# A change to a kernel

A Trainium2 kernel in Tile. Each change is traced through the code before it is run; then its result is given, and at the end why.

## The inputs

From the reference program:

~~~python
D_MODEL = 1024
BATCH = 1
SEQ = 512
DEPTH = 2
HEAD_DIM = 64
N_HEADS_DSWA = 8
DSWA_GROUPS = ((128, 1), (512, 4), (2048, 16))
N_HEADS_DIFF = 4
DIFF_VDIM = 2 * HEAD_DIM
WIDTH_DSWA = N_HEADS_DSWA * HEAD_DIM
WIDTH_DIFF = N_HEADS_DIFF * DIFF_VDIM
MIX_WIDTH = WIDTH_DSWA + WIDTH_DIFF
IN_SPLITS = (WIDTH_DSWA,) * 4 + (WIDTH_DIFF,) * 4
IN_COLS = sum(IN_SPLITS)
ROPE_THETA = 500000.0
ROPE_DIM = HEAD_DIM // 4
PLE_DIM = 256
Q_BLOCK = 128
RMS_EPS = 1e-6
SUBLN_EPS = 1e-5
kernel_name = "hymba_dswa_diffattn_ple"
_drawn_inputs = setup_inputs
def setup_inputs(seed: int = 0) -> dict:
    key = jax.random.key(seed)
    ks = jax.random.split(key, 16)
    f32 = jnp.float32
    nrm = lambda k, shape, scale: jax.random.normal(k, shape, f32) * scale
    return {
        "x": nrm(ks[0], (BATCH, SEQ, D_MODEL), 1.0),
        "p": nrm(ks[1], (DEPTH, BATCH, SEQ, PLE_DIM), 1.0),
        "attn_norm_gain": 1.0 + nrm(ks[2], (DEPTH, D_MODEL), 0.02),
        "w_in": nrm(ks[3], (DEPTH, D_MODEL, IN_COLS), D_MODEL ** -0.5),
        "w_out": nrm(ks[4], (DEPTH, MIX_WIDTH, D_MODEL), MIX_WIDTH ** -0.5),
        "lambda_q1": nrm(ks[5], (DEPTH, HEAD_DIM), 0.1),
        "lambda_k1": nrm(ks[6], (DEPTH, HEAD_DIM), 0.1),
        "lambda_q2": nrm(ks[7], (DEPTH, HEAD_DIM), 0.1),
        "lambda_k2": nrm(ks[8], (DEPTH, HEAD_DIM), 0.1),
        "subln_gain": 1.0 + nrm(ks[9], (DEPTH, DIFF_VDIM), 0.02),
        "ple_norm_gain": 1.0 + nrm(ks[10], (DEPTH, D_MODEL), 0.02),
        "w_ple_gate": nrm(ks[11], (DEPTH, D_MODEL, D_MODEL), D_MODEL ** -0.5),
        "w_ple": nrm(ks[12], (DEPTH, PLE_DIM, D_MODEL), 0.5 * PLE_DIM ** -0.5),
        "final_norm_gain": 1.0 + nrm(ks[13], (D_MODEL,), 0.02),
    }
def setup_inputs(seed=0):
    import zlib
    import numpy as np
    out = dict(_drawn_inputs(seed))
    spreads = {}
    factors = {'attn_norm_gain': 3.275,
     'subln_gain': 6.817,
     'ple_norm_gain': 8.0,
     'final_norm_gain': 2.745}
    for name, (base, spread) in spreads.items():
        noise = np.random.default_rng([zlib.crc32(name.encode()), seed]).standard_normal(out[name].shape)
        drawn = base * np.exp(spread * noise) if base else spread * noise
        out[name] = __import__('jax').numpy.asarray(drawn.astype(out[name].dtype))
    for name, factor in factors.items():
        out[name] = (out[name] * factor).astype(out[name].dtype)
    return out
~~~

## The kernel

This version passes the check below.

~~~python
import bisect
import math
import numpy as np
import concourse.bass as bass
from concourse import mybir
from concourse.masks import make_identity
F32 = mybir.dt.float32
F32R = mybir.dt.float32r
AF = mybir.ActivationFunctionType
OP = mybir.AluOpType
PSUM = bass.MemoryType.PSUM
DRAM = bass.MemoryType.DRAM
D = 1024
S = 512
DEPTH = 2
HD = 64
PLE = 256
T = S // 128
KB = D // 128
ROPE_THETA = 500000.0
ROPE_DIM = 16
NEG = -1.0e30
EPS = 1e-6
SUB_EPS = 1e-5
QOFF = [0, 128, 384, 768]
UNITS = 48
def const_tables():
    half = ROPE_DIM // 2
    inv = np.power(np.float32(ROPE_THETA),
                   -np.arange(half, dtype=np.float32) * np.float32(2.0 / ROPE_DIM)).astype(np.float32)
    ang = (np.arange(S, dtype=np.float32)[:, None] * inv[None, :]).astype(np.float32)
    cos, sin = np.cos(ang).T, np.sin(ang).T
    c = np.ones((128, S), np.float32)
    s = np.zeros((128, S), np.float32)
    for h in (0, 64):
        c[h:h + half] = cos
        c[h + half:h + ROPE_DIM] = cos
        s[h:h + half] = -sin
        s[h + half:h + ROPE_DIM] = sin
    r = np.arange(128)[:, None]
    k = np.arange(512)[None, :]
    dist = 384 + r - k
    mult = (((dist >= 0) & (dist <= 128)).astype(np.int64) + ((dist >= 0) & (dist % 4 == 0))
            + ((dist >= 0) & (dist % 16 == 0)))
    ma = np.where(mult > 0, 8.0 * np.log(np.maximum(mult, 1)), NEG).astype(np.float32)
    md = np.where(dist >= 0, 0.0, NEG).astype(np.float32)
    return np.ascontiguousarray(np.stack([c, s, ma, md], axis=1))
class Plan:
    def __init__(self):
        self.pieces, self.items = [], []
    def pe(self, t, us, f, *a):
        self.pieces.append((t, len(self.pieces), us, f, a))
    def at(self, t, us, f, *a):
        self.items.append((t, us, f, a))
    def run(self):
        clock, places, times, todo = 0.0, [], [], []
        for t, n, us, f, a in sorted(self.pieces, key=lambda x: x[:2]):
            todo.append((clock, 0, n, f, a))
            places.append(t)
            clock += us
            times.append(clock)
        for n, (t, us, f, a) in enumerate(self.items):
            i = bisect.bisect_right(places, t)
            todo.append(((times[i - 1] if i else 6.0 * t) + us, 1, n, f, a))
        for _, _, _, f, a in sorted(todo, key=lambda x: x[:3]):
            f(*a)
SEQ = ["vd", "d0", "d1", "va", "a0", "a1", "gd", "ga", "o0", "o1", "p0", "p1"]
QD = [7.6, 8.6, 9.6, 10.6, 11.6, 12.6, 13.6, 14.6]
QA = [19.6, 20.6, 21.6, 22.6, 23.6, 24.6, 25.6, 26.6]
LT, LP, LO = 1.5, 2.15, 1.1
PASSES = ((0, 0), (0, 1), (1, 0))
TO = [0, 512, 896, 1152]
def trunk(tc, x, p, attn_gain, w_in, w_out, lq1, lk1, lq2, lk2, subln, ple_gain, w_gate, w_ple,
          final_gain, tables, out):
    nc = tc.nc
    x2 = x.rearrange("b s d -> (b s) d")
    out2 = out.rearrange("b s d -> (b s) d")
    ACT, DVE, POOL, mm = nc.scalar, nc.vector, nc.gpsimd, nc.tensor.matmul
    with tc.tile_pool(name="sb", bufs=1) as sb, tc.tile_pool(name="ps", bufs=1, space=PSUM) as psp, \
            tc.tile_pool(name="dr", bufs=1, space=DRAM) as drp:
        XY = [sb.tile([128, 16 * 512], F32R, name=f"xy{i}") for i in range(2)]
        NPAIR = 5
        RING = sb.tile([128, NPAIR, 2, 2, 512], F32R, name="ring")
        NSTG = 3
        STG = sb.tile([128, NSTG, 2, 512], F32, name="stg")
        QK = sb.tile([128, 2, 5, 512], F32R, name="qk")
        NT = sb.tile([128, 3, 512], F32R, name="nt")
        FR = sb.tile([128, 12 * 512], F32, name="fr")
        PT = sb.tile([128, 2, 1280], F32R, name="pt")
        OF = sb.tile([128, 8, 512], F32, name="of")
        MISC = sb.tile([128, 3, 512], F32, name="misc")
        CT = sb.tile([128, 4, 512], F32, name="ct")
        IDT = sb.tile([128, 128], F32, name="idt")
        ST = sb.tile([128, 192], F32, name="st")
        hsave = drp.tile([S, D], F32, name="hsave")
        BANK = [psp.tile([128, 512], F32, name=f"b{i}") for i in range(8)]
        C, SN, MA, MD = (CT[:, i, :] for i in range(4))
        NHALF = ST[:, 0:4]
        LAM = [ST[:, 4 + l:5 + l] for l in range(DEPTH)]
        GSUB = [ST[:, 8 + l:9 + l] for l in range(DEPTH)]
        SS = ST[:, 16:32]
        RS = ST[:, 32:36]
        VAR = ST[:, 36:40]
        DST = ST[:, 40:56]
        HST = ST[:, 64:128]
        FRB = FR.rearrange("p (b n) -> p b n", n=512)
        def H(t, h):
            return FRB[:, 2 * t + h, :]
        def HT(t):
            return FR[:, 1024 * t:1024 * (t + 1)]
        def XN(t, h):
            return FRB[:, 8 + 2 * (t % 2) + h, :]
        PB = [FR[:, 1280 * i:1280 * (i + 1)] for i in range(3)]
        RT = [[FR[:, 3840 + 1024 * i + 512 * j:3840 + 1024 * i + 512 * (j + 1)] for j in range(2)]
              for i in range(2)]
        def UT(reg, lo, kb):
            return XY[reg][:, (8 * lo + kb) * 512:(8 * lo + kb + 1) * 512]
        def UT4(reg, lo, k0, t):
            v = XY[reg][:, (8 * lo + k0) * 512:(8 * lo + k0 + 4) * 512]
            return v.rearrange("p (k n) -> p k n", n=512)[:, :, t * 128:(t + 1) * 128]
        def VD(reg, j):
            return XY[reg][:, j * 1024:(j + 1) * 1024].rearrange("p (h s d) -> p h s d", h=4, s=2)
        def VA(reg, j):
            return XY[reg][:, 4096 + j * 1024:4096 + (j + 1) * 1024].rearrange(
                "p (h s d) -> p h s d", h=8, s=2)
        GN = [OF[:, 2 * i:2 * i + 2, :].rearrange("p a n -> p (a n)") for i in range(2)]
        PTF = OF[:, 4:6, :]
        TH = [OF[:, 6 + i, :] for i in range(2)]
        PLT = [PT[:, i, 0:1024].rearrange("p (k n) -> p k n", k=2) for i in range(2)]
        plan = Plan()
        at, pe = plan.at, plan.pe
        nbank = [0]
        def bank():
            nbank[0] += 1
            return BANK[2 + (nbank[0] - 1) % 6]
        def move(dst, src):
            nc.sync.dma_start(dst.bitcast(F32), src.bitcast(F32))
        loads = []
        def add_pair(t, us, src, hi, lo, eng):
            loads.append((t, us, src, hi, lo, eng))
        def stage(n):
            return OF[:, 4:6, :] if n == NSTG else STG[:, (n - (n > NSTG)) % NSTG]
        def emit_loads():
            order = sorted(range(len(loads)), key=lambda i: loads[i][:2])
            for n, i in enumerate(order):
                t, us, src, hi, lo, eng = loads[i]
                st = stage(n)
                def load(st=st, src=src):
                    nc.sync.dma_start(st, src)
                def high(st=st, hi=hi):
                    ACT.activation(hi, st, AF.Copy)
                def low(k, st=st, hi=hi, lo=lo, eng=eng):
                    eng[k].tensor_sub(lo[:, k], st[:, k], hi[:, k])
                if n <= NSTG:
                    at(-9.0, 0.1 * n, load)
                else:
                    prev = loads[order[n - NSTG - (n < 2 * NSTG + 1)]]
                    at(prev[0], prev[1] + 3.5, load)
                at(t, us, high)
                for k in range(2):
                    at(t, us + 1.0 + 0.5 * k, low, k)
        npair = [0]
        def chunk(s0, src, k0=0):
            slots = {}
            for r in range(4):
                slot = npair[0] % NPAIR
                npair[0] += 1
                row = (r + k0 // 2) % 4
                slots[row] = slot
                if s0 == 0:
                    t, us = -1.0, 1.4 + 1.5 * r
                    eng = [DVE, POOL]
                else:
                    t, us = (s0 - 1.5, 0.0) if r == 0 else (s0 - 1 + 0.25 * r, 0.1)
                    eng = [POOL, POOL] if r < 3 else [DVE, POOL]
                add_pair(t, us, src[row], RING[:, slot, 0], RING[:, slot, 1], eng)
            def w(lo, kb):
                return RING[:, slots[kb // 2], lo, kb % 2, :]
            return w
        nunit = [0]
        def unit(s, w, ureg, kind, idx, done, k0=0):
            o = BANK[nunit[0] % 2]
            nunit[0] += 1
            def part(i):
                kb = (i + k0) % KB
                for n, (ul, wl) in enumerate(PASSES):
                    if kind == "tok":
                        a, b = UT(ureg, ul, kb)[:, idx * 128:(idx + 1) * 128], w(wl, kb)
                    else:
                        a, b = w(wl, kb)[:, idx * 128:(idx + 1) * 128], UT(ureg, ul, kb)
                    mm(o, a, b, start=(i == 0 and n == 0), stop=(i == KB - 1 and n == 2))
            for i in range(KB):
                pe(s + i / 8, 0.648, part, i)
            done(s + 0.99, o)
        def sumsq(t, h, eng=ACT):
            acc = SS[:, 2 * t + h:2 * t + h + 1]
            if eng is ACT:
                ACT.activation(XN(t, h), H(t, h), AF.Square, scale=1.0 / 32, accum_out=acc)
            else:
                DVE.tensor_tensor_reduce(XN(t, h), H(t, h), H(t, h), scale=1.0 / D, scalar=0.0,
                                         op0=OP.mult, op1=OP.add, accum_out=acc)
        def rstd(t):
            DVE.tensor_scalar(VAR[:, t:t + 1], SS[:, 2 * t:2 * t + 1], SS[:, 2 * t + 1:2 * t + 2],
                              EPS, op0=OP.add, op1=OP.add)
            POOL.tensor_tensor(RS[:, t:t + 1], VAR[:, t:t + 1], NHALF[:, 0:1], op=OP.pow)
        def xn(t, h, gain):
            DVE.scalar_tensor_tensor(XN(t, h), H(t, h), RS[:, t:t + 1],
                                     gain[:, 512 * h:512 * (h + 1)], op0=OP.mult, op1=OP.mult)
        def norm_T(t0, us0, tt, t, gain, reg):
            at(t0, us0, rstd, t)
            for h in range(2):
                at(t0, us0 + 1.0 + 0.7 * h, xn, t, h, gain)
                b = {}
                def tr(h=h, b=b):
                    b[0] = bank()
                    for k in range(4):
                        nc.tensor.transpose(b[0][:, k * 128:(k + 1) * 128],
                                            XN(t, h)[:, k * 128:(k + 1) * 128], IDT)
                def hi(h=h, b=b):
                    ACT.activation(UT4(reg, 0, 4 * h, t), b[0].rearrange("p (k n) -> p k n", n=128), AF.Copy)
                def lo(h=h, b=b):
                    DVE.tensor_sub(UT4(reg, 1, 4 * h, t), b[0].rearrange("p (k n) -> p k n", n=128),
                                   UT4(reg, 0, 4 * h, t))
                pe(tt + 0.13 * h, 0.436, tr)
                at(tt + 0.13 * h, 0.1, hi)
                at(tt + 0.13 * h, 0.65, lo)
        def load_gain(i, src):
            nc.sync.dma_start(GN[i], src.partition_broadcast(128))
        GROW = MISC[0:1, 1:3, :].rearrange("p a n -> p (a n)")
        ONES = MISC[0:1, 0, 0:128]
        def setup():
            DVE.memset(NHALF, -0.5)
            ACT.activation(ST[:, 132:136], NHALF, AF.Exp)
            DVE.memset(ONES, 1.0)
            make_identity(nc, IDT)
        def load_x(t, h=None):
            cols = slice(0, D) if h is None else slice(512 * h, 512 * h + 512)
            nc.sync.dma_start(HT(t)[:, cols], x2[t * 128:(t + 1) * 128, cols])
        def first_gain():
            nc.sync.dma_start(GROW, attn_gain[0].unsqueeze(0))
        def gain_all():
            for h in range(2):
                b = bank()
                mm(b, ONES, GROW[:, 512 * h:512 * (h + 1)], start=True, stop=True)
                DVE.tensor_copy(GN[0][:, 512 * h:512 * (h + 1)], b)
        def load_tables(i):
            nc.sync.dma_start(CT[:, 2 * i:2 * i + 2, :], tables[:, 2 * i:2 * i + 2, :])
        LR = MISC[:, 0, :].rearrange("p (l a d) -> p l a d", l=DEPTH, a=4)
        def load_lambdas():
            for l in range(DEPTH):
                for a, v in enumerate((lq1, lk1, lq2, lk2)):
                    nc.sync.dma_start(LR[:, l, a, :], v[l].partition_broadcast(128))
                nc.sync.dma_start(GSUB[l], subln[l].rearrange("(p o) -> p o", o=1))
        def lambdas():
            tmp = ST[:, 128:132]
            for l in range(DEPTH):
                for c in range(2):
                    DVE.tensor_tensor_reduce(MISC[:, 1, 0:64], LR[:, l, 2 * c], LR[:, l, 2 * c + 1],
                                             scale=1.0, scalar=0.0, op0=OP.mult, op1=OP.add,
                                             accum_out=tmp[:, 2 * l + c:2 * l + c + 1])
            ACT.activation(tmp, tmp, AF.Exp)
            for l in range(DEPTH):
                li = 0.8 - 0.6 * math.exp(-0.3 * l)
                DVE.scalar_tensor_tensor(LAM[l], tmp[:, 2 * l + 1:2 * l + 2], -li,
                                         tmp[:, 2 * l:2 * l + 1], op0=OP.add, op1=OP.subtract)
                DVE.tensor_scalar(GSUB[l], GSUB[l], 0.5 * (1.0 - li), None, op0=OP.mult)
        at(-10, 0, setup)
        at(-10, 1, load_x, 0, 0)
        at(-10, 2, load_x, 0, 1)
        at(-10, 3, first_gain)
        for t in range(1, T):
            at(-8, t, load_x, t)
        at(0, 0.5, load_tables, 0)
        at(0, 0.6, load_tables, 1)
        at(0, 0.7, load_lambdas)
        at(3.5, 0, lambdas)
        pe(-2, 0, gain_all)
        pe(-0.95, 5.0, lambda: None)
        pe(-0.05, 1.5, lambda: None)
        for t in range(T):
            for h in range(2):
                at(t - 1, 0.1 * h, sumsq, t, h, (ACT, DVE)[h])
            norm_T(t - 1, 1.0, t - (0.3 if t else 0.9), t, GN[0], 0)
        nP = [0]
        nst = [0]
        def softmax_rows(b, pr, e, mask):
            r = {}
            buf = QK[:, pr % 2]
            q, k1, k2 = buf[:, e], buf[:, 2 + e], buf[:, 4]
            a = slice(64 * e, 64 * e + 64)
            def qk(i):
                if i == 0:
                    r["P"] = PB[nP[0] % 3]
                    nP[0] += 1
                    s = HST[:, 16 * (nst[0] % 4):16 * (nst[0] % 4) + 16]
                    nst[0] += 1
                    r["m"], r["d"], r["r"] = (s[:, 4 * j:4 * j + 4] for j in range(3))
                if i in (0, 2, 3):
                    r["b"] = bank()
                o = r["b"][:, 128:384] if i == 1 else r["b"][:, 0:(i + 1) * 128]
                r[i] = o
                n = (i + 1) * 128
                mm(o, q[:, i * 128:(i + 1) * 128], k1[:, 0:n], start=True, stop=False)
                mm(o, q[a, i * 128:(i + 1) * 128], k2[a, 0:n], start=False, stop=True)
            def pq(i):
                return r["P"][:, QOFF[i]:QOFF[i] + (i + 1) * 128]
            def mx(i):
                DVE.tensor_tensor_reduce(pq(i), r[i], mask[:, 512 - (i + 1) * 128:], scale=-0.125,
                                         scalar=3.0e38, op0=OP.add, op1=OP.min,
                                         accum_out=r["m"][:, i:i + 1])
            def ex(i):
                ACT.activation(pq(i), pq(i), AF.Exp, bias=r["m"][:, i:i + 1], scale=-1.0,
                               accum_out=r["d"][:, i:i + 1])
            def rec():
                DVE.reciprocal(r["r"], r["d"])
            for i in range(4):
                pe(b + (0.0, 0.01, 0.13, 0.26)[i], (0.11, 0.22, 0.33, 0.43)[i], qk, i)
                at(b + (0.01, 0.01, 0.13, 0.26)[i], 0.1 + 0.05 * i, mx, i)
                at(b + 0.26, (0.3, 0.7, 1.2, 1.8)[i], ex, i)
            at(b + 0.26, 2.6, rec)
            r["pq"] = pq
            return r
        def transposed(tb, r):
            bk = {}
            W, O = [512, 384, 384], [0, 512, 896]
            def tr(g):
                bk[g] = bank()
                c = 0
                for j in ((0,), (1,), (2, 3))[g]:
                    for i in range(j, 4):
                        nc.tensor.transpose(bk[g][:, c:c + 128], r["pq"](i)[:, j * 128:(j + 1) * 128], IDT)
                        c += 128
            def hi(g):
                ACT.activation(PT[:, 0, O[g]:O[g] + W[g]], bk[g][:, :W[g]], AF.Copy)
            def lo(g):
                DVE.tensor_sub(PT[:, 1, O[g]:O[g] + W[g]], bk[g][:, :W[g]], PT[:, 0, O[g]:O[g] + W[g]])
            for g in range(3):
                pe(tb + 0.13 * g, (0.436, 0.327, 0.327)[g], tr, g)
                at(tb + 0.13 * g, 0.1, hi, g)
                at(tb + 0.13 * g, 0.65, lo, g)
        def head_a(l, B, pr, e, vreg):
            b = B + QA[2 * pr + e]
            r = softmax_rows(b, pr, e, MA)
            def norm(i):
                DVE.tensor_scalar(r["pq"](i), r["pq"](i), r["r"][:, i:i + 1], 0.5, op0=OP.mult, op1=OP.mult)
            for i in range(4):
                at(b + 0.26, 2.7 + 0.25 * i, norm, i)
            transposed(b + LT, r)
            o = {}
            def pv(j):
                if j == 0:
                    o[0] = bank()
                v = VA(vreg, j)[:, 2 * pr + e].rearrange("p s d -> p (s d)")
                for lo in range(2):
                    mm(o[0][:, j * 128:], v, PT[:, lo, TO[j]:TO[j] + 512 - j * 128],
                       start=(j == 0 and lo == 0), stop=(j == 3 and lo == 1))
            def ev1():
                ACT.activation(MISC[0:64, e, :], o[0][64:128, :], AF.Copy)
            def ev2():
                DVE.tensor_add(OF[64 * e:64 * e + 64, pr, :], o[0][0:64, :], MISC[0:64, e, :])
            for j in range(4):
                pe(b + LP + 0.05 * j, (0.432, 0.324, 0.216, 0.216)[j], pv, j)
            at(b + LP + 0.15, 0.1, ev1)
            at(b + LP + 0.15, 0.65, ev2)
        def head_d(l, B, pr, vreg):
            r1 = softmax_rows(B + QD[2 * pr], pr, 0, MD)
            b = B + QD[2 * pr + 1]
            r2 = softmax_rows(b, pr, 1, MD)
            def lam():
                DVE.tensor_scalar(r2["r"], r2["r"], LAM[l], None, op0=OP.mult)
            def comb(i):
                DVE.tensor_scalar(r2["pq"](i), r2["pq"](i), r2["r"][:, i:i + 1], None, op0=OP.mult)
                DVE.scalar_tensor_tensor(r1["pq"](i), r1["pq"](i), r1["r"][:, i:i + 1], r2["pq"](i),
                                         op0=OP.mult, op1=OP.add)
            at(b + 0.26, 2.7, lam)
            for i in range(4):
                at(b + 0.26, 2.8 + 0.5 * i, comb, i)
            transposed(b + LT, r1)
            o = {}
            def pv(i):
                if i % 2 == 0:
                    o[i // 2] = bank()
                ob = o[i // 2][:, (i % 2) * 256:(i % 2) * 256 + 256]
                for j in range(i + 1):
                    v = VD(vreg, j)[:, pr].rearrange("p s d -> p (s d)")
                    for lo in range(2):
                        c = TO[j] + (i - j) * 128
                        mm(ob, PT[:, lo, c:c + 128], v, start=(j == 0 and lo == 0),
                           stop=(j == i and lo == 1))
            tmp = MISC[:, 0, :].rearrange("p (i d) -> p i d", i=4)
            ot = MISC[:, 1, :].rearrange("p (i d) -> p i d", i=4)
            jk = MISC[:, 2, 0:128]
            def half(g, s):
                return o[g].rearrange("p (i s d) -> p i s d", i=2, s=2)[:, :, s, :]
            def ev1(g):
                ACT.activation(tmp[:, 2 * g:2 * g + 2, :], half(g, 1), AF.Copy)
            def ev2(g):
                DVE.tensor_add(ot[:, 2 * g:2 * g + 2, :], half(g, 0), tmp[:, 2 * g:2 * g + 2, :])
            def sq(i):
                ACT.activation(jk, ot[:, i, :], AF.Square, accum_out=DST[:, i:i + 1])
            def rs():
                DVE.tensor_scalar(DST[:, 4:8], DST[:, 0:4], 1.0 / 128, SUB_EPS, op0=OP.mult, op1=OP.add)
                POOL.tensor_tensor(DST[:, 8:12], DST[:, 4:8], NHALF, op=OP.pow)
            def sc():
                DVE.tensor_mul(ot, ot, DST[:, 8:12].unsqueeze(2).to_broadcast([128, 4, 128]))
            def tr():
                o[2] = bank()
                for i in range(4):
                    nc.tensor.transpose(o[2][:, i * 128:(i + 1) * 128], ot[:, i, :], IDT)
            def ev3():
                ACT.activation(OF[:, 4 + pr, :], o[2], AF.Copy, scale=GSUB[l])
            for i in range(4):
                pe(b + LP + 0.07 * i, 0.218 * (i + 1), pv, i)
            for g in range(2):
                at(b + LP + 0.07 + 0.14 * g, 0.1, ev1, g)
                at(b + LP + 0.07 + 0.14 * g, 0.45, ev2, g)
            e = b + LP + 0.21
            for i in range(4):
                at(e, 0.8 + 0.3 * i, sq, i)
            at(e, 2.1, rs)
            at(e, 3.4, sc)
            pe(e + LO, 0.436, tr)
            at(e + LO, 0.1, ev3)
        SHUF = list(range(8, 16)) + list(range(8)) + list(range(16, 32))
        nrt = [0]
        def qk_done(pr, isk):
            def done(t, o):
                r = {}
                buf = QK[:, pr % 2]
                def rot1():
                    r[0] = RT[nrt[0] % 2]
                    nrt[0] += 1
                    DVE.stream_shuffle(r[0][1], o, SHUF)
                    DVE.tensor_mul(r[0][0], o, C)
                def rot2():
                    POOL.tensor_mul(r[0][1], r[0][1], SN)
                    POOL.tensor_add(r[0][0], r[0][0], r[0][1])
                def hi():
                    ACT.activation(NT[:, 2 * isk], r[0][0], AF.Copy)
                def lo():
                    DVE.tensor_sub(buf[:, 4] if isk else NT[:, 1], r[0][0], NT[:, 2 * isk])
                def place_hi():
                    for e in range(2):
                        src = NT[64 * e:64 * e + 64, 2 * isk]
                        move(buf[64 * e:64 * e + 64, 2 * isk + e], src)
                        if isk:
                            move(buf[64 - 64 * e:128 - 64 * e, 2 + e], src)
                def place_lo():
                    for e in range(2):
                        move(buf[64 - 64 * e:128 - 64 * e, e], NT[64 * e:64 * e + 64, 1])
                at(t, 0.05, rot1)
                at(t, 1.3, rot2)
                at(t, 3.9, hi)
                at(t, 4.4, place_hi)
                at(t, 4.4, lo)
                if not isk:
                    at(t, 5.0, place_lo)
            return done
        def v_done(view, nh):
            def done(t, o):
                src = o.rearrange("p (h d) -> p h d", h=nh)
                def hi():
                    ACT.activation(view[:, :, 0, :], src, AF.Copy)
                def lo():
                    DVE.tensor_sub(view[:, :, 1, :], src, view[:, :, 0, :])
                at(t, 0.05, hi)
                at(t, 0.6, lo)
            return done
        def gate_done(kb, ureg, lo_from):
            def done(t, o):
                sg = MISC[:, 2, :]
                def f():
                    ACT.activation(sg, o, AF.Tanh, scale=0.5)
                    DVE.scalar_tensor_tensor(sg, sg, 1.0, o, op0=OP.add, op1=OP.mult)
                def g():
                    DVE.tensor_mul(OF[:, kb, :], OF[:, kb, :], sg)
                def hi():
                    ACT.activation(UT(ureg, 0, kb), OF[:, kb, :], AF.Copy)
                def lo():
                    DVE.tensor_sub(UT(ureg, 1, kb), OF[:, kb, :], UT(ureg, 0, kb))
                at(t, 0.05, f)
                at(t, 1.3, g)
                at(t, 2.0, hi)
                at(max(t, lo_from + 0.1 * (kb % 4)), 2.5, lo)
            return done
        def wout_done(t, h):
            def done(s, o):
                def add():
                    DVE.tensor_add(H(t, h), H(t, h), o)
                at(s, 0.05, add)
                at(s, 0.7, sumsq, t, h)
            return done
        def ple_done(t, h, r):
            def done(s, o):
                th = TH[t % 2]
                def f():
                    ACT.activation(th, o, AF.Tanh, scale=0.5)
                    DVE.scalar_tensor_tensor(th, th, 1.0, r[0], op0=OP.add, op1=OP.mult)
                def g():
                    DVE.tensor_add(H(t, h), H(t, h), th)
                at(s, 0.05, f)
                at(s, 1.3, g)
                at(s, 1.9, sumsq, t, h)
            return done
        for l in range(DEPTH):
            B = UNITS * l
            X, Y = l % 2, 1 - l % 2
            wi = w_in[l]
            at_of = {name: B + 4 * i for i, name in enumerate(SEQ)}
            def qk_chunk(name, g):
                s0 = at_of[name]
                w = chunk(s0, wi[CHUNK[name]])
                for n, c in enumerate((0, 2, 1, 3)):
                    unit(s0 + n, w, X, "col", c, qk_done(2 * g + n // 2, n % 2))
            def v_chunk(name, view, nh):
                s0 = at_of[name]
                w = chunk(s0, wi[CHUNK[name]])
                for t in range(T):
                    unit(s0 + t, w, X, "tok", t, v_done(view(Y, t), nh))
            def g_chunk(name, kb0):
                s0 = at_of[name]
                w = chunk(s0, wi[CHUNK[name]])
                for i in range(4):
                    unit(s0 + i, w, X, "col", i, gate_done(kb0 + i, Y, B + QA[7] + LP + 0.2))
            def o_chunk(name, h):
                s0 = at_of[name]
                w = chunk(s0, w_out[l, h], 4)
                for t in range(T):
                    unit(s0 + t, w, Y, "tok", t, wout_done(t, h), 4)
                    if h:
                        norm_T(s0 + t + 0.99, 1.4, s0 + t + 2.2, t, GN[1], X)
            def p_chunk(name, h):
                s0 = at_of[name]
                w = chunk(s0, w_gate[l, h])
                for t in range(T):
                    r = {}
                    def ple_mm(t=t, r=r):
                        r[0] = bank()
                        n = 0
                        for kb in range(2):
                            for ul, wl in PASSES:
                                mm(r[0], PLT[ul][:, kb, t * 128:(t + 1) * 128], QK[:, h, 2 * wl + kb, :],
                                   start=(n == 0), stop=(n == 5))
                                n += 1
                    pe(s0 + t + 0.7, 1.296, ple_mm)
                    unit(s0 + t, w, X, "tok", t, ple_done(t, h, r))
                    e = s0 + t + 0.99
                    if h and l + 1 < DEPTH:
                        def save(t=t):
                            nc.sync.dma_start(hsave[t * 128:(t + 1) * 128, :], HT(t))
                        at(e, 2.0, save)
                        norm_T(e, 2.6, s0 + t + 2.4, t, GN[0], Y)
                    elif h:
                        def fin(t=t):
                            rstd(t)
                            for k in range(2):
                                xn(t, k, GN[0])
                                nc.sync.dma_start(out2[t * 128:(t + 1) * 128, 512 * k:512 * k + 512], XN(t, k))
                        at(e, 2.6, fin)
            for name in SEQ:
                if name == "vd":
                    v_chunk(name, VD, 4)
                elif name == "va":
                    v_chunk(name, VA, 8)
                elif name[0] == "d":
                    qk_chunk(name, int(name[1]))
                elif name[0] == "a":
                    qk_chunk(name, int(name[1]))
                elif name == "gd":
                    g_chunk(name, 4)
                elif name == "ga":
                    g_chunk(name, 0)
                elif name[0] == "o":
                    o_chunk(name, int(name[1]))
                else:
                    p_chunk(name, int(name[1]))
            for pr in range(4):
                head_d(l, B, pr, Y)
                for e in range(2):
                    head_a(l, B, pr, e, Y)
            def reload(t, l=l):
                nc.sync.dma_start(HT(t), (x2 if l == 0 else hsave)[t * 128:(t + 1) * 128, :])
            for t in range(T):
                at(B + 29.6 + 0.1 * t, 0, reload, t)
            def load_p(l=l):
                nc.sync.dma_start(PTF, p[l])
            def p_hi(kb):
                ACT.activation(PLT[0][:, kb, :], PTF[:, kb, :], AF.Copy, scale=0.5)
            def p_lo(kb):
                DVE.scalar_tensor_tensor(PLT[1][:, kb, :], PTF[:, kb, :], 0.5, PLT[0][:, kb, :],
                                         op0=OP.mult, op1=OP.subtract)
            at(B + 33.0, 0, load_p)
            for kb in range(2):
                at(B + 35.3 + 0.3 * kb, 0.1, p_hi, kb)
                at(B + 35.3 + 0.3 * kb, 0.65, p_lo, kb)
            at(B + 33.1, 0, load_gain, 1, ple_gain[l])
            at(B + 33.2, 0, load_gain, 0, attn_gain[l + 1] if l + 1 < DEPTH else final_gain)
            for h in range(2):
                add_pair(B + 36.4 + 2 * h, 0, w_ple[l, h, 0], QK[:, h, 0:2], QK[:, h, 2:4], [POOL, POOL])
        emit_loads()
        with tc.manual_schedule():
            plan.run()
_INS = ["x", "p", "attn_norm_gain", "w_in", "w_out", "lambda_q1", "lambda_k1", "lambda_q2", "lambda_k2",
        "subln_gain", "ple_norm_gain", "w_ple_gate", "w_ple", "final_norm_gain"]
def layout(name, a):
    a = np.asarray(a)
    if name == "p":
        a = a[:, 0].transpose(0, 2, 1).reshape(DEPTH, 2, 128, S).transpose(0, 2, 1, 3)
    elif name in ("w_in", "w_out", "w_ple_gate", "w_ple"):
        if name == "w_in":
            qa, ka, va, ga, qd, kd, vd, gd = np.split(a, 8, axis=2)
            cols = [c[:, :, 256 * g:256 * g + 256] for q, k in ((qa, ka), (qd, kd)) for g in range(2) for c in (q, k)]
            a = np.concatenate(cols + [va, ga, vd, gd], axis=2)
        d, k, n = a.shape
        a = a.reshape(d, k // 256, 2, 128, n // 512, 512).transpose(0, 4, 1, 3, 2, 5)
    return np.ascontiguousarray(a)
CHUNK = {"a0": 0, "a1": 1, "d0": 2, "d1": 3, "va": 4, "ga": 5, "vd": 6, "gd": 7}
def kernel(**inputs):
    import concourse.bacc as _bacc
    import concourse.tile as _tile
    from concourse.bass_utils import run_bass_kernel_spmd as _run
    nc = _bacc.Bacc("TRN2", target_bir_lowering=False, num_devices=1)
    arrays, args = {}, []
    for name in _INS + ["tables"]:
        a = const_tables() if name == "tables" else layout(name, inputs[name])
        arrays[f"in_{name}_dram"] = a
        args.append(nc.dram_tensor(f"in_{name}_dram", a.shape, mybir.dt.from_np(a.dtype),
                                   kind="ExternalInput").ap())
    args.append(nc.dram_tensor("out_0_dram", (1, S, D), F32, kind="ExternalOutput").ap())
    with _tile.TileContext(nc) as tc:
        trunk(tc, *args)
    r = _run(nc, [arrays], core_ids=[0])
    return r.results[0]["out_0_dram"]
~~~

## The check

Each version is built for the chip and then run in the instruction-level simulator with its race detector on. The run must end, and the outputs must be finite and agree with the reference within bounds. A version can fail by a data race, a semaphore race, a deadlock, NaN or inf, wrong values, a read of memory that it has not written, or a refusal by the build. The simulator fills memory that was never written with NaN and refuses most reads of bytes that still belong to an earlier tile. Tile gives a tile its slot at its first write; tiles of one tag take their slots in the order in which the code first writes them, while other ready work may be reordered; a deadlock over slots is found when the kernel is built. The race detector takes semaphore waits and drains, with what follows from them, as order. Queue order serves between TensorE's matmuls and transposes, except in the row-tile case below; on another engine it does not order a compute instruction's write after an earlier compute instruction's read, whatever the distance. It also counts as data races, when nothing orders them, two engines on one PSUM bank and 32-partition quadrant, reads included; two matmuls from different row tiles of one tiling mode into one bank and quadrant; and two Pool instructions in which different Q7 cores both read or both write the same 16 partitions, the cores being counted from each operand's start partition. A wait on an engine's compute instruction covers its earlier compute instructions. Most reads of SBUF or PSUM bytes last written under another tensor's name are refused, padding included.

## Change 1, to the kernel above

~~~diff
--- before.py
+++ after.py
@@ -130,6 +130,7 @@
         plan = Plan()
         at, pe = plan.at, plan.pe
         nbank = [0]
+        NWARM = 8
         def bank():
             nbank[0] += 1
             return BANK[2 + (nbank[0] - 1) % 6]
@@ -168,7 +169,7 @@
                 row = (r + k0 // 2) % 4
                 slots[row] = slot
                 if s0 == 0:
-                    t, us = -1.0, 1.4 + 1.5 * r
+                    t, us = -3.0, 1.3 + 1.5 * r
                     eng = [DVE, POOL]
                 else:
                     t, us = (s0 - 1.5, 0.0) if r == 0 else (s0 - 1 + 0.25 * r, 0.1)
@@ -207,9 +208,11 @@
             DVE.scalar_tensor_tensor(XN(t, h), H(t, h), RS[:, t:t + 1],
                                      gain[:, 512 * h:512 * (h + 1)], op0=OP.mult, op1=OP.mult)
         def norm_T(t0, us0, tt, t, gain, reg):
-            at(t0, us0, rstd, t)
+            if gain is not None:
+                at(t0, us0, rstd, t)
             for h in range(2):
-                at(t0, us0 + 1.0 + 0.7 * h, xn, t, h, gain)
+                if gain is not None:
+                    at(t0, us0 + 1.0 + 0.7 * h, xn, t, h, gain)
                 b = {}
                 def tr(h=h, b=b):
                     b[0] = bank()
@@ -232,17 +235,25 @@
             DVE.memset(NHALF, -0.5)
             ACT.activation(ST[:, 132:136], NHALF, AF.Exp)
             DVE.memset(ONES, 1.0)
+            DVE.memset(PT[:, 0, 0:512].bitcast(F32), 0.0)
             make_identity(nc, IDT)
         def load_x(t, h=None):
             cols = slice(0, D) if h is None else slice(512 * h, 512 * h + 512)
             nc.sync.dma_start(HT(t)[:, cols], x2[t * 128:(t + 1) * 128, cols])
         def first_gain():
             nc.sync.dma_start(GROW, attn_gain[0].unsqueeze(0))
+        def warm_up():
+            b = bank()
+            for i in range(NWARM):
+                mm(b, PT[:, 0, 0:128], PT[:, 0, 0:512], start=(i == 0), stop=(i == NWARM - 1))
+        GB = {}
         def gain_all():
             for h in range(2):
-                b = bank()
-                mm(b, ONES, GROW[:, 512 * h:512 * (h + 1)], start=True, stop=True)
-                DVE.tensor_copy(GN[0][:, 512 * h:512 * (h + 1)], b)
+                GB[h] = bank()
+                mm(GB[h], ONES, GROW[:, 512 * h:512 * (h + 1)], start=True, stop=True)
+        def keep_gain():
+            for h in range(2):
+                DVE.tensor_copy(GN[0][:, 512 * h:512 * (h + 1)], GB[h])
         def load_tables(i):
             nc.sync.dma_start(CT[:, 2 * i:2 * i + 2, :], tables[:, 2 * i:2 * i + 2, :])
         LR = MISC[:, 0, :].rearrange("p (l a d) -> p l a d", l=DEPTH, a=4)
@@ -264,23 +275,32 @@
                 DVE.scalar_tensor_tensor(LAM[l], tmp[:, 2 * l + 1:2 * l + 2], -li,
                                          tmp[:, 2 * l:2 * l + 1], op0=OP.add, op1=OP.subtract)
                 DVE.tensor_scalar(GSUB[l], GSUB[l], 0.5 * (1.0 - li), None, op0=OP.mult)
+        def xn_first(h):
+            DVE.scalar_tensor_tensor(XN(0, h), H(0, h), RS[:, 0:1], GB[h], op0=OP.mult, op1=OP.mult)
         at(-10, 0, setup)
-        at(-10, 1, load_x, 0, 0)
-        at(-10, 2, load_x, 0, 1)
-        at(-10, 3, first_gain)
+        at(-10, 1, first_gain)
+        for h in range(2):
+            at(-10, 2 + h, load_x, 0, h)
         for t in range(1, T):
             at(-8, t, load_x, t)
         at(0, 0.5, load_tables, 0)
         at(0, 0.6, load_tables, 1)
         at(0, 0.7, load_lambdas)
         at(3.5, 0, lambdas)
-        pe(-2, 0, gain_all)
-        pe(-0.95, 5.0, lambda: None)
-        pe(-0.05, 1.5, lambda: None)
-        for t in range(T):
+        pe(-3, 4.3, warm_up)
+        pe(-2, 1.0, gain_all)
+        pe(-1, 1.5, lambda: None)
+        for h in range(2):
+            at(-3, -1.0 + 0.1 * h, sumsq, 0, h, (ACT, DVE)[h])
+        at(-3, 0.5, rstd, 0)
+        for h in range(2):
+            at(-2, 0.5 + 0.7 * h, xn_first, h)
+        at(-2, 3.0, keep_gain)
+        norm_T(None, 0, -0.9, 0, None, 0)
+        for t in range(1, T):
             for h in range(2):
                 at(t - 1, 0.1 * h, sumsq, t, h, (ACT, DVE)[h])
-            norm_T(t - 1, 1.0, t - (0.3 if t else 0.9), t, GN[0], 0)
+            norm_T(t - 1, 1.0, t - 0.3, t, GN[0], 0)
         nP = [0]
         nst = [0]
         def softmax_rows(b, pr, e, mask):
~~~

### Trace

1. Hunks, in order.
- `NWARM = 8` is a new constant.
- `chunk`, for `s0 == 0`: the weight splits move from anchor -1.0 to -3.0, with `us = 1.3 + 1.5 * r`. They touch RING slots 0 to 3 and the staging buffers.
- `norm_T`: `rstd` and `xn` are skipped when `gain is None`.
- `setup`: a VectorE memset of `PT[:, 0, 0:512]` through an F32 view.
- `warm_up`: one bank, 8 matmuls on PT. `gain_all` now leaves its results in PSUM in `GB`, and `keep_gain` copies them to `GN[0]`.
- `xn_first` reads `GB[h]`. The gain row is loaded before x.
- The start-up pieces change: `pe(-0.95, 5.0, ...)` and `pe(-0.05, 1.5, ...)` go; `pe(-3, 4.3, warm_up)`, `pe(-2, 1.0, gain_all)` and `pe(-1, 1.5, ...)` come in. `norm_T(None, 0, -0.9, 0, None, 0)` serves token block 0.

2. The emission clock. `Plan.run` sorts pieces by place and gives each the clock before its own cost. Under `tc.manual_schedule()` the calls follow the sorted `todo`.
- -3 `warm_up`: starts 0, ends 4.3.
- -2 `gain_all`: starts 4.3, ends 5.3.
- -1 empty piece: starts 5.3, ends 6.8.
- -0.9 `tr` h=0: starts 6.8, ends 7.236.
- -0.77 `tr` h=1: starts 7.236, ends 7.672.
- 0 `part(0)` of the first `vd` unit: starts 7.672, ends 8.320.
- 0.125 `part(1)`: starts 8.320; `part(2)`: 8.968.
An item is placed at the end of the last piece not after its anchor, plus `us`; anchors before all pieces use `6.0 * t`.

3. Start-up loads and memsets. `at(-10, ...)` gives -60 for `setup`, -59 for `first_gain`, and -58 and -57 for the two halves of x block 0. Weight loads come near -54 and x blocks 1 to 3 at -47 to -45. All precede clock 0, so each has a writer before its reader.

4. Is the warm-up legal and written? The memset covers 512 columns, and `mm(b, PT[:, 0, 0:128], PT[:, 0, 0:512], ...)` reads just those. The output is 512 fp32 columns, one 2 KiB bank, with `start` on i=0. The F32 view onto an F32R tile is also how `move` writes QK with `dst.bitcast(F32)`. Whether the builder makes a further demand on a memset producer is not printed; no fault follows from the visible lines.

5. PSUM banks. `bank()` yields BANK[2] for `warm_up`, 3 and 4 for `GB`, 5 and 6 for the two transposes of block 0, and 7 next. Units use BANK[0] and BANK[1]. Does anything reuse 3 or 4 before `keep_gain`? Its anchor is -2, so 5.3 + 3.0 = 8.3. The first block 1 transpose sits at place 0.7, after parts 0 to 5, at 7.672 + 6 × 0.648 = 11.56; the two take banks 7 and 2. BANK[3] is asked for later still, so the copies come first.

6. Normalisation of block 0. `sumsq` has 4.3 - 1.0 = 3.3 and 3.4; `rstd` 4.8; `xn_first` 5.3 + 0.5 = 5.8 and 6.5. `GB` is filled by `gain_all` at 4.3. Each `tr`, at 6.8 and 7.236, comes after its `xn_first`. `xn_first` has one tensor input in SBUF and one in PSUM; the Trainium skill's PSUM page allows VectorE one PSUM tensor input, so the operands are legal. Block 1's `xn` falls at 8.32 + 1.0 + 1.0 = 10.32, after `keep_gain` at 8.3, so GN[0] is written.

7. Weight splits for the first chunk. `high` for r=0 is 4.3 + 1.3 = 5.6; `low` is at 6.6 and 7.1. `part(0)` at 7.672 and `part(1)` at 8.320 find both. r=1: `low` at 8.1 and 8.6, readers at 8.968 and 9.616. r=2: 9.6 and 10.1, readers at 10.264 and 10.912. r=3: 11.1 and 11.6, readers at 11.996 and 13.08, counting the inserted transposes. Every weight is emitted before its reader.

8. The activations for that first unit. `hi` for h=0 has anchor -0.9: 7.236 + 0.1 = 7.336. `lo` for h=0 is 7.236 + 0.65 = 7.886. For h=1, `hi` is 7.672 + 0.1 = 7.772 and `lo` 8.322. Does `part(0)` at 7.672 need `lo`? `PASSES = ((0, 0), (0, 1), (1, 0))`, and the third pass has `ul = 1`: `UT(ureg, ul, kb)[:, idx * 128:(idx + 1) * 128]` with ureg 0, kb 0, idx 0. That is XY[0] columns 4096 to 4223. All three passes are issued in one call, at 7.672.

9. Who writes those columns earlier? `lo` writes `UT4(reg, 1, 0, 0)`, whose first block is exactly columns 4096 to 4223, at 7.886. The `hi` call at 7.336 writes only columns below 4096. In layer 0, VD and VA write region Y = 1, so not XY[0]. There is no memset of XY. The matmul is therefore emitted before its operand's first writer. Tile's tracking follows traced order, so the later `lo` is ordered after this read, not before it.

10. Previously the removed `pe(-0.05, 1.5, lambda: None)` stood between the transposes and `part(0)`, delaying it 1.5 beyond the second `tr`; that put both `lo` calls, 0.65 after their transposes, ahead of it. The replacement at -1 stands before the transposes and gives no such delay. `part(1)` at 8.320 is after `lo` h=0, and `part(4)` at 10.264 is after `lo` h=1, so only `part(0)` is exposed.

11. Later blocks. For block 1, `tr` h=0 ends at 11.996, its `lo` is at 12.646, and the unit at s=1 starts at 13.728. That order holds, so the fault stays with block 0.

12. Weighing. The forecast is a read of never-written bytes by the third pass of the first `vd` matmul group, certain because the order is fixed by the arithmetic. The unseen builder rule on the memset of PT is only a lesser possibility.

Verdict before the run: it reads memory that it has not written, or goes out of bounds (chance of passing: 4 in 100).

### Result

The version read memory that it had not written, or went out of bounds.

~~~text
RuntimeError: Attempt to read data for sbuf tensor xy0_63 (id: 6) accessed memory that's uninitialized
~~~

## Trying a fix

Steps 8 to 10 found it: `xy0_63` is likely `XY[0]`, whose columns 4096 to 4223 `part(0)` reads at 7.672, before `lo` at 7.886. Dropping `pe(-0.05, 1.5, ...)` set it off. The repair must delay `part(0)` after the transposes; `pe(-1, ...)` cannot.

~~~diff
--- before.py
+++ after.py
@@ -291,4 +291,5 @@
         pe(-2, 1.0, gain_all)
         pe(-1, 1.5, lambda: None)
+        pe(-0.05, 1.0, lambda: None)
         for h in range(2):
             at(-3, -1.0 + 0.1 * h, sumsq, 0, h, (ACT, DVE)[h])
~~~

`part(0)` now starts at 8.672, after both `lo` calls of block 0 at 7.886 and 8.322. The weight splits keep their clocks while their readers move 1.0 later, and `keep_gain` at 8.3 still precedes block 1's `xn`, now at 11.32. Bank order is unchanged. What remains is a fault that the stopped run hid, such as a numerical one or a race in the warm-up; none is visible in the lines. Chance of passing: 93 in 100.

The patched version passed the check.

The run confirms that emitting `part(0)` after both `lo` calls clears the check; the patched version was not run on a chip. It cures the fault and puts back 1.0 of the removed 1.5 at -0.05, keeping the rest of the change. "The repair must delay `part(0)`" is too strong: the 0.65 offset of `lo` in `norm_T` is another place, since an offset of 0.4 emits it at 7.636, before 7.672.

## Why change 1 failed

The deciding rule comes from the code and the message: emission order decides what a read sees, and the simulator refuses most reads of unwritten bytes, this matmul's among them. Before the change, the 1.5 gap between the transposes and `part(0)` protected the read, because each `lo` comes only 0.65 after its transpose.

On a chip the program would also multiply by whatever those SBUF bytes held, since the writer is traced after the matmul. That harm follows from the code and was not run.

The trace in hindsight. The forecast was right. Steps 8 and 9 decided it, and step 10 found the removed gap. Step 4 left open whether the builder demands more of the memset on PT. The failing version got as far as a simulated read, so its build accepted that line, and the patched version passed with it. Step 12's lesser builder doubt is closed the same way. The message does not name the instruction, but the recount leaves `part(0)` as the only exposed reader in the first unit, and the patched version, which only delays the pieces from `part(0)` on and the items anchored to them, passed.

To carry over. When a change moves, adds or removes a piece, or alters a cost, an anchor or an offset, in a schedule that emits calls by computed clock, recompute the emission time of each affected first writer, including both halves of a high/low split, against the first call that reads what it writes.
